# A change to a kernel

A Trainium2 kernel in raw Bass. Each change is traced through the code before it is run; then its result is given, and at the end why.

## The inputs

From the reference program:

~~~python
D_MODEL = 1024
BATCH = 1
SEQ = 2048
DEPTH = 1
DEC_BATCH = 8
DEC_SEQ = 4
PAST_LEN = 16384
PAGE_SIZE = 128
S5_WIDTH = D_MODEL // 2
S5_GROUP = 16
S5_GROUPS = S5_WIDTH // S5_GROUP
S5_STATE = 64
GLA_HEADS = 4
GLA_KEY_WIDTH = D_MODEL // 4
GLA_VAL_WIDTH = D_MODEL // 2
GLA_DK = GLA_KEY_WIDTH // GLA_HEADS
GLA_DV = GLA_VAL_WIDTH // GLA_HEADS
GLA_GATE_RANK = 16
GLA_TAU = 16.0
GLA_CHUNK = 64
D_FF = 4 * D_MODEL
EPS = 1e-6
OFF_U = 0
OFF_Q = OFF_U + S5_WIDTH
OFF_K = OFF_Q + GLA_KEY_WIDTH
OFF_V = OFF_K + GLA_KEY_WIDTH
OFF_R = OFF_V + GLA_VAL_WIDTH
OFF_A = OFF_R + GLA_VAL_WIDTH
OFF_GS = OFF_A + GLA_GATE_RANK
OFF_GG = OFF_GS + D_MODEL
IN_WIDTH = OFF_GG + D_MODEL
kernel_name = "s5_gla_gated_hybrid_step"
_drawn_inputs = setup_inputs
def setup_inputs(seed: int = 0) -> dict:
    key = jax.random.key(seed)
    ks = jax.random.split(key, 32)
    f32 = jnp.float32
    nrm = lambda i, shape, scale: jax.random.normal(ks[i], shape, f32) * scale
    n_idx = jnp.arange(S5_STATE, dtype=f32)[None, :]
    return {
        "x_prompt": nrm(0, (BATCH, SEQ, D_MODEL), 1.0),
        "x_sample": nrm(1, (DEC_BATCH, DEC_SEQ, D_MODEL), 1.0),
        "state_s5_re": nrm(2, (DEC_BATCH, S5_GROUPS, S5_STATE), 1.0),
        "state_s5_im": nrm(3, (DEC_BATCH, S5_GROUPS, S5_STATE), 1.0),
        "state_gla": nrm(4, (DEC_BATCH, GLA_HEADS, GLA_DK, GLA_DV), 0.5),
        "g_mix": 1.0 + nrm(5, (D_MODEL,), 0.02),
        "w_in": nrm(6, (D_MODEL, IN_WIDTH), D_MODEL ** -0.5),
        "lam_re": -0.5 + nrm(7, (S5_GROUPS, S5_STATE), 0.01),
        "lam_im": jnp.pi * n_idx + nrm(8, (S5_GROUPS, S5_STATE), 0.01),
        "log_dt": jax.random.uniform(ks[9], (S5_GROUPS,), f32, math.log(1e-3), math.log(1e-1)),
        "b_re": nrm(10, (S5_GROUPS, S5_STATE, S5_GROUP), (2.0 * S5_GROUP) ** -0.5),
        "b_im": nrm(11, (S5_GROUPS, S5_STATE, S5_GROUP), (2.0 * S5_GROUP) ** -0.5),
        "c_re": nrm(12, (S5_GROUPS, S5_GROUP, S5_STATE), (2.0 * S5_STATE) ** -0.5),
        "c_im": nrm(13, (S5_GROUPS, S5_GROUP, S5_STATE), (2.0 * S5_STATE) ** -0.5),
        "d_skip": nrm(14, (S5_GROUPS, S5_GROUP), 1.0),
        "w_s5_glu": nrm(15, (S5_WIDTH, S5_WIDTH), S5_WIDTH ** -0.5),
        "w_gate_up": nrm(16, (GLA_GATE_RANK, GLA_KEY_WIDTH), GLA_GATE_RANK ** -0.5),
        "b_gate": nrm(17, (GLA_KEY_WIDTH,), 0.01),
        "g_gla_norm": 1.0 + nrm(18, (GLA_DV,), 0.02),
        "w_s5_br": nrm(19, (S5_WIDTH, D_MODEL), S5_WIDTH ** -0.5),
        "w_gla_br": nrm(20, (GLA_VAL_WIDTH, D_MODEL), GLA_VAL_WIDTH ** -0.5),
        "w_out": nrm(21, (D_MODEL, D_MODEL), D_MODEL ** -0.5),
        "g_ffn": 1.0 + nrm(22, (D_MODEL,), 0.02),
        "w_ff1": nrm(23, (D_MODEL, D_FF), D_MODEL ** -0.5),
        "w_ff2": nrm(24, (D_FF, D_MODEL), D_FF ** -0.5),
        "g_final": 1.0 + nrm(25, (D_MODEL,), 0.02),
    }
def setup_inputs(seed=0):
    import zlib
    import numpy as np
    out = dict(_drawn_inputs(seed))
    spreads = {}
    factors = {'lam_re': 4.161, 'b_gate': 8.0, 'g_gla_norm': 8.0, 'g_ffn': 3.249, 'g_final': 2.777}
    for name, (base, spread) in spreads.items():
        noise = np.random.default_rng([zlib.crc32(name.encode()), seed]).standard_normal(out[name].shape)
        drawn = base * np.exp(spread * noise) if base else spread * noise
        out[name] = jnp.asarray(drawn.astype(out[name].dtype))
    for name, factor in factors.items():
        out[name] = (out[name] * factor).astype(out[name].dtype)
    return out
~~~

## The kernel

This version passes the check below. Parts that the changes do not touch are left out, as marked.

~~~python
from contextlib import ExitStack
import concourse.bass as bass
import numpy as np
from concourse import mybir
F32 = mybir.dt.float32
F32R = mybir.dt.float32r
U8 = mybir.dt.uint8
ALU = mybir.AluOpType
ACT = mybir.ActivationFunctionType
P = 128
D_MODEL = 1024
SEQ = 2048
DEC_BATCH, DEC_SEQ = 8, 4
S5_WIDTH, S5_GROUP, S5_GROUPS, S5_STATE = 512, 16, 32, 64
HEADS, DK, DV = 4, 64, 128
RANK = 16
RANK_LO, RANK_W = 32, 48
# ... lines 18 to 20 left out
HALVES = 2
TP = SEQ // HALVES
DS = DEC_BATCH // HALVES
DT = DS * DEC_SEQ
N = TP + DT
QS = DEC_BATCH
QT = QS * DEC_SEQ
NT = [TP, TP + QT]
W = NT[1]
BLK = [[(0, 512), (512, 512)], [(0, 352), (352, 352), (704, 352)]]
NB = [len(blocks) for blocks in BLK]
WIDE = [blocks[0][1] for blocks in BLK]
KT_D = D_MODEL // P
KT_S = S5_WIDTH // P
WB = 4 * P
RING = 4
RAW = 2
J = 8
PAIRS = S5_GROUPS // 2
# ... lines 40 to 46 left out
X_PIECE = 2
# ... lines 48 to 58 left out
IT_A = 0
# ... lines 60 to 64 left out
IT_FF = IT_OUT + 4
ITERS = IT_FF + 32
# ... lines 67 to 85 left out
JOB_FIRST = []
# ... lines 87 to 94 left out
B_EACH = [[(1, 3, 1), (1, 3, 2)] * (CHUNKS // 2), [(2, 4, 2)] * CHUNKS + [(0, 2, 0)]]
# ... lines 96 to 101 left out
def b_parts(half, c, place):
    first = sum(sum(each) for each in B_EACH[half][:c]) + sum(B_EACH[half][c][:place])
# ... lines 104 to 114 left out
RT = 8 * W
A_H, A_H1, A_O, A_Z, A_M = 0, RT, 2 * RT, 3 * RT, 4 * RT
A_G = 5 * RT
# ... lines 118 to 123 left out
X_HI = [A_H, A_Z]
X_LO = [A_H1, A_O]
QKV = [A_Z, A_H1]
WORK = [A_M, A_H]
SIDE = [A_O, A_M]
S_WA, S_WH = 0, 1024
S_LOW, S_GT = 3072, [3072 + W, 0]
# ... lines 131 to 146 left out
E_JUNK, E_MS = E_ST[0], E_ST[1] + 2 * YC[1]
E_NORM = A_E
# ... lines 149 to 160 left out
NORM = [{"x": 0, "ffn": 1, "y": 3}, {"x": 2, "ffn": 4, "y": 5}]
# ... lines 162 to 166 left out
SP_X, SP_OG, SP_Z5, SP_O5, SP_MG, SP_H2, SP_ALL = 0, 8, 12, 16, 20, 28, 36
V_MIX, V_FFN, V_FIN, V_BG, V_GLA, V_SEQ = 0, 8, 16, 24, 26, 27
V_ALL = V_SEQ + DS
# ... lines 170 to 196 left out
def build(nc, xT, wpack, wa, wgu_d, vec_d, ident_d, masks_d, dmask_d, s5small, b_d, c_d, cbd_d, dcol_d,
# ... lines 198 to 203 left out
    with ExitStack() as ctx:
# ... lines 205 to 211 left out
        def sem(name):
            return ctx.enter_context(nc.semaphore(name))
        w_raw = sb("w_raw", [P, RAW, WB])
        w_hi = sb("w_hi", [P, RING, WB], F32R)
        w_lo = sb("w_lo", [P, RING, WB], F32R)
# ... lines 217 to 220 left out
        ones = sb("ones", [P, P])
        vec = sb("vec", [P, V_ALL])
# ... lines 223 to 232 left out
        eps = sb("eps", [P, 1])
# ... lines 234 to 236 left out
        ps = ctx.enter_context(nc.psum_tensor("ps", [P, 8, 512], F32))
        w_landed = [sem(f"w_landed{s}") for s in range(RAW)]
        w_split = [sem(f"w_split{s}") for s in range(RING)]
        w_used = [sem(f"w_used{s}") for s in range(RING)]
        set_read = [sem("set0_read"), sem("set1_read")]
        dense_done = sem("dense_done")
        dense_read = [sem("dense0_read"), sem("dense1_read")]
# ... lines 244 to 251 stand in the diff
        sq_ready, sq_used, ssum_ready, ms_done = sem("sq_ready"), sem("sq_used"), sem("ssum_ready"), sem("ms_done")
        ms_read, root_ready = sem("ms_read"), sem("root_ready")
        full_ready, hi_ready, split_ready = sem("full_ready"), sem("hi_ready"), sem("split_ready")
        u_pad, u_landed = sem("u_pad"), sem("u_landed")
        u_stored = [sem("u_stored0"), sem("u_stored1")]
        wa_split, low_done, low_ready, gpre_done = sem("wa_split"), sem("low_done"), sem("low_ready"), sem("gpre_done")
# ... lines 258 to 287 left out
        def ft(half, at, k=0):
            return tile(fa, half, at, k)
        def rt(half, at, k=0):
            return tile(ra, half, at, k)
        def hf(half, at, k=0):
            return tile(ra, half, at, k).bitcast(F32)
        def fv(at, n):
            return fa[:, at:at + n]
# ... lines 296 to 335 left out
        def sum_bank(n, b):
            return 3 + b if n == NORM[0]["y"] else 6 + b % 2
# ... lines 338 to 341 left out
        def _(sp):
            def gla_gate_back(half, m):
                sp.wait_ge(gg_stored[m % 2], (half * 4 + m // 2 + 1) * 16)
                sp.dma_start(ft(half, X_LO[half], m), gg_dram[m, :, 0:NT[half]]).then_inc(gg_landed[m], 16)
            def s5_gate_back(half, m):
                sp.wait_ge(gs_stored[m % 2], (half * 4 + m // 2 + 1) * 16)
                sp.dma_start(ft(half, X_HI[half], m), gs_dram[m, :, 0:NT[half]]).then_inc(gs_landed[m], 16)
            def first_gate_back(half):
                sp.wait_ge(gg_stored[0], (half * 4 + 1) * 16)
                sp.wait_ge(mul_ready, half * CHUNKS + STEPS[half])
                sp.dma_start(ft(half, A_G, 1), gg_dram[0, :, 0:NT[half]]).then_inc(gg_landed[0], 16)
            def branch_loads(half, n):
                if n == FIRST_GATE:
                    first_gate_back(half)
                elif n == 0:
                    sp.wait_ge(*job_used(half, ("gg", KT_D - 1)))
                    gla_gate_back(half, 1)
                elif n == 1:
                    m, yc = KT_S - 1, YC[half]
                    sp.wait_ge(yrow_read, (half + 1) * TWOS)
                    rows = fv(SIDE[half] + S_Y + m * S_YM[half], J * yc)
                    for j in range(J):
                        sp.dma_start(y_dram[half][m].rearrange("(g h) j c -> j h g c", h=S5_GROUP)[j],
                                     rows[j * 16:(j + 1) * 16, :].rearrange("p (g c) -> p g c", c=yc)).then_inc(yrow3_stored, 16)
                    sp.wait_ge(yrow3_stored, (half + 1) * 16 * J)
                    sp.dma_start(fv(SIDE[half] + S_Y + m * S_YM[half], J * yc), y_dram[half][m].rearrange("p j c -> p (j c)")
                                 ).then_inc(yperm_landed[m], 16)
                elif n in GATES_BACK:
                    kind, m = GATES_BACK[n]
                    for x in (m, m + 1):
                        if kind == "gg":
                            gla_gate_back(half, x)
# ... lines 374 to 380 stand in the diff
                sp.wait_ge(ones_ready, 1)
                for at in (0, RANK_LO):
                    sp.dma_start(wgu[at:at + RANK, :], wgu_d).then_inc(wgu_landed, 16)
                for dst, src in mask_floats:
                    sp.dma_start(dst, src).then_inc(masks_landed, 16)
                sp.dma_start(fv(SIDE[0] + S_WA, KT_D * P), wa).then_inc(wa_landed, 16)
                sp.dma_start(fv(B_C, 512), b_d).then_inc(bc_landed, 16)
                sp.dma_start(fv(B_C + 512, 512), c_d).then_inc(bc_landed, 16)
                sp.dma_start(fv(B_CBD, 1024), cbd_d).then_inc(cbd_landed, 16)
            for half in range(HALVES):
                for i in range(IT_FF * RING):
                    branch_loads(half, i - JOB_FIRST[JOB["bg", 0]] - RING)
                    k = i - JOB_FIRST[JOB["u", 1]] - RING - RAW
                    if half and 0 <= k < KT_D:
                        sp.wait_ge(y_ready, k + 1)
                        sp.dma_start(yT[0, :, k * N:k * N + TP], ft(0, X_HI[0], k)).then_inc(y_stored, 16)
# ... lines 397 to 399 left out
                    if g >= RAW:
                        sp.wait_ge(w_split[(g - RAW) % RING], (g - RAW) // RING + 1)
                    sp.dma_start(w_raw[:, g % RAW, :], wpack[LOADS[i]]).then_inc(w_landed[g % RAW], 16)
                with sp.Fori(IT_FF, ITERS) as it:
                    for s in range(RING):
                        sp.wait_ge(w_split[(s - RAW) % RING], half * ITERS + it + (1 if s >= RAW else 0))
# ... lines 406 to 408 left out
            for b, (c0, cn) in enumerate(BLK[half]):
                for k in range(0, KT_D, 2):
                    sp.wait_ge(y_ready, KT_D + 4 * b + k // 2 + 1)
# ... lines 412 to 414 left out
                    sp.dma_start(out[half][:, :, c0:c0 + own], y[:, :, c0:c0 + own]).then_inc(y_stored, 16)
                    if own < cn:
                        sp.dma_start(out[0][:, :, TP:N], y[:, :, N:W]).then_inc(y_stored, 16)
        @block.gpsimd
        def _(pool):
            pool.memset(zero[:, :], 0.0)
            pool.drain()
            def split(s, n):
                raw = w_raw[:, s % RAW, :]
                pool.wait_ge(w_landed[s % RAW], (n * (RING // RAW) + s // RAW + 1) * 16)
                if not isinstance(n, int):
                    pool.wait_ge(w_used[s], n)
                pool.tensor_tensor(w_hi[:, s, :], raw, zero[:, :].to_broadcast([P, WB]), ALU.subtract)
                pool.drain()
                pool.tensor_tensor(w_lo[:, s, :], raw, w_hi[:, s, :].bitcast(F32), ALU.subtract
# ... lines 430 to 436 stand in the diff
                    split(s, n)
        @block.tensor
        def _(pe):
            def set_free(half, s, stage, n):
                pe.wait_ge(set_read[s], set_count(half, s, stage, n))
            def three(out, wh, wl, h, l, first, last):
                pe.matmul(out, wh, h, start=first, stop=False)
                pe.matmul(out, wh, l, start=False, stop=False)
                return pe.matmul(out, wl, h, start=False, stop=last)
            def tiles_of(half, s, k, total, wh, wl, hi, lo):
                for b, (c0, cn) in enumerate(BLK[half]):
                    ins = three(ps[:, 3 * s + b, 0:cn], wh, wl, hi(k)[:, c0:c0 + cn], lo(k)[:, c0:c0 + cn],
                                k == 0, k == total - 1)
                return ins
            def product(half, s, blocks, hi, lo):
                for n, (place, it) in enumerate(blocks):
                    pe.wait_ge(w_split[place], it + 1)
# ... lines 454 to 456 left out
                    last.then_inc(w_used[place], 1)
            def dense(half, job, b, x, hi, lo, part=None):
                j = JOB[job]
                first, end = JOB_FIRST[j], JOB_FIRST[j + 1]
# ... lines 461 to 465 left out
                place, use = (first + x) % RING, half * ITERS + (first + x) // RING + 1
                if b == 0:
                    pe.wait_ge(w_split[place], use)
                for q in range(4):
                    k = 4 * x + q
                    if part is not None:
                        pe.wait_ge(split_ready, half * SP_ALL + part + k + 1)
                    last = three(out, w_hi[:, place, q * P:(q + 1) * P], w_lo[:, place, q * P:(q + 1) * P],
                                 hi(k)[:, c0:c0 + cn], lo(k)[:, c0:c0 + cn], k == 0, k == 4 * (end - first) - 1)
                if b == NB[half] - 1:
                    last.then_inc(w_used[place], 1)
                elif first + x == end - 1:
                    last.then_inc(dense_done, 1)
            def dense_block(half, job, b, hi, lo):
                for x in range(JOB_FIRST[JOB[job] + 1] - JOB_FIRST[JOB[job]]):
                    dense(half, job, b, x, hi, lo)
            def dense_tile(half, job, hi, lo):
                for b in range(NB[half]):
                    dense_block(half, job, b, hi, lo)
            def row_sums(n, squares):
                pe.wait_ge(ssum_ready, n + 1)
                for b, (c0, cn) in enumerate(BLK[NORM_HALF[n]]):
                    if b == 2 and sum_bank(n, b) == sum_bank(n, 0):
                        pe.wait_ge(ms_read, SUM_BASE[n] + 1)
                    pe.matmul(ps[:, sum_bank(n, b), 0:cn], ones[:, :], fv(squares + c0, cn), start=True, stop=True
                              ).then_inc(ms_done, 1)
            def tile_pair(half, stage, n, it, hi, lo):
# ... lines 493 to 498 stand in the diff
                    set_free(half, s, stage, 0)
                for n in range(2):
                    if alone and n == 0:
                        for s in range(2):
                            if s:
                                set_free(half, s, stage, 0)
                            pe.wait_ge(w_split[2 * s], it + 1)
                            for k in range(4):
                                pe.wait_ge(split_ready, half * SP_ALL + split + k + 1)
                                last = tiles_of(half, s, k, KT_D, w_hi[:, 2 * s, k * P:(k + 1) * P],
                                                w_lo[:, 2 * s, k * P:(k + 1) * P], hi, lo)
                            last.then_inc(w_used[2 * s], 1)
                        if between:
                            between()
                        continue
                    for s in range(2):
# ... lines 515 to 527 stand in the diff
                            last = tiles_of(half, s, k, KT_D, w_hi[:, place, q * P:(q + 1) * P],
                                            w_lo[:, place, q * P:(q + 1) * P], hi, lo)
                            if q == 3:
                                last.then_inc(w_used[place], 1)
                    if between and n == 0:
                        between()
# ... lines 534 to 560 left out
            def values(half, m):
                pe.wait_ge(*block_read(half, ("v", m), NB[half] - 1))
                if m >= 2:
                    pe.wait_ge(vt_ready, half * HEADS + m - 1)
                elif half == 0 and m == 0:
                    pe.wait_ge(t_ready, J)
                    pe.wait_ge(p_ready, PAIRS // 2)
                set_free(half, m % 2, "out", 0)
                stage, bank = SIDE[half] + S_STAGE[m % 2], 3 * (m % 2)
                for c in range(CHUNKS):
                    last = pe.transpose(ps[:, bank + c // 4, c % 4 * DV:(c % 4 + 1) * DV], fv(stage + c * C, C), ident[:, :])
                if half:
                    last = pe.transpose(ps[0:QT, bank + 2, 0:DV], fv(stage + TP, QT), ident[:, :])
                last.then_inc(vt_done, 1)
# ... lines 575 to 724 left out
            def last_sums(half, b):
                n, (c0, cn) = NORM[half]["y"], BLK[half][b]
                out = ps[:, LAST_SUM[b], 0:cn]
                pe.wait_ge(ssum_ready, n + b + 1)
                pe.matmul(out, ones[:, :], ft(half, WORK[half])[:, c0:c0 + cn], start=True, stop=False)
                pe.wait_ge(last_sq, RING * (b + 1))
                pe.matmul(out, ones[:, :], ft(half, WORK[half], KT_D - 1)[:, c0:c0 + cn], start=False, stop=True
                          ).then_inc(ms_done, 1)
            def ff_last(half):
                g, hb = FF_GROUPS - 1, X_LO[half]
                hi, lo = (lambda k: rt(half, hb, k)), (lambda k: rt(half, hb, 4 + k))
# ... lines 736 to 740 left out
                pe.wait_ge(ms_read, SUM_BASE[NORM[half]["ffn"] + 1])
                for b, (c0, cn) in enumerate(BLK[half]):
                    for x in range(RING):
                        if b == 0:
                            if x == RING - 1:
                                set_free(half, 1, "ff", ff_set(g, "down") + LAST // 2)
                            pe.wait_ge(w_split[x], half * ITERS + IT_FF + ff_it(g, "down") + 2)
                        elif b == 2:
                            pe.wait_ge(last_read, x + 1)
                            if x == LAST_SUM[0]:
                                pe.wait_ge(ms_read, SUM_BASE[NORM[half]["y"]] + 1)
# ... lines 752 to 759 left out
            def gate_products(half):
                pe.wait_ge(low_ready, half + 1)
                pe.wait_ge(wgu_landed, 32)
                if half:
                    pe.wait_ge(ms_read, SUM_BASE[NORM[half - 1]["y"] + 1])
                for t in range(2):
                    s = 1 - t
                    set_free(half, s, "gate", 0)
                    for b, (c0, cn) in enumerate(BLK[half]):
                        low = SIDE[half] + S_LOW + c0
# ... lines 770 to 772 left out
            def low_rank(half):
                set_free(half, 0, "gate", 0)
                pe.wait_ge(wa_split, half + 1)
                for k in range(KT_D):
                    at = SIDE[half] + S_WH + k * RANK_W
                    both, high = ra[:, at:at + RANK_W], ra[:, at:at + RANK]
                    hi, lo = rt(half, X_HI[half], k), rt(half, X_LO[half], k)
                    for b, (c0, cn) in enumerate(BLK[half]):
                        def times_hi():
                            return pe.matmul(ps[0:RANK_W, b, 0:cn], both, hi[:, c0:c0 + cn], start=k == 0, stop=k == KT_D - 1)
                        if k < KT_D - 1:
                            times_hi()
                        pe.matmul(ps[0:RANK, b, 0:cn], high, lo[:, c0:c0 + cn], start=False, stop=False)
                        if k == KT_D - 1:
                            last = times_hi()
                last.then_inc(low_done, 1)
# ... lines 789 to 798 stand in the diff
                    set_free(half, 1, "gate", 0)
                    row_sums(NORM[half - 1]["y"], QKV[half] + Q_V)
                dense_tile(half, ("k", 1), x_hi, x_lo)
                low_rank(half)
                dense_tile(half, ("u", 0), x_hi, x_lo)
                gate_products(half)
                for m in range(1, KT_S):
                    dense_tile(half, ("u", m), x_hi, x_lo)
                dense_tile(half, ("v", 0), x_hi, x_lo)
# ... lines 808 to 905 left out
                if half + 1 < HALVES:
                    pe.wait_ge(ms_read, SUM_BASE[NORM[half]["ffn"] + 1])
# ... lines 908 to 911 left out
        def _(act):
            def evac(half, s, dst, func=ACT.Copy, **kw):
                return act.activation(cols(half, dst), psum_cols(half, s), func, **kw)
            def block_used(half, place, it):
                act.wait_ge(w_used[place], half * ITERS + it + 1)
# ... lines 917 to 921 left out
            def evac_block(half, job, b, dst, func=ACT.Copy, **kw):
                block_done(half, job, b)
                c0, cn = BLK[half][b]
                act.activation(dst[:, c0:c0 + cn], ps[:, block_bank(half, job, b), 0:cn], func, **kw
                               ).then_inc(block_read(half, job, b)[0], 1)
            def evac_tile(half, job, dst, func=ACT.Copy, **kw):
                for b in range(NB[half]):
                    evac_block(half, job, b, dst, func, **kw)
            def tile_read(half, job):
                act.wait_ge(*block_read(half, job, NB[half] - 2))
                act.wait_ge(*block_read(half, job, NB[half] - 1))
            def norm_root(n, at):
                half = NORM_HALF[n]
                for b, (c0, cn) in enumerate(BLK[half]):
                    act.wait_ge(ms_done, SUM_BASE[n] + b + 1)
                    act.activation(ft(half, at)[:, c0:c0 + cn], ps[:, sum_bank(n, b), 0:cn], ACT.Ln, bias=eps[:, :],
# ... lines 938 to 945 stand in the diff
                for k in range(0, KT_D, X_PIECE):
                    dst = fv(X_LO[half] + k * W, X_PIECE * W).rearrange("p (k n) -> p k n", n=W)
                    def src(h):
                        return xT[h, :, k * N:(k + X_PIECE) * N].rearrange("p (k n) -> p k n", n=N)
# ... lines 950 to 957 stand in the diff
                if half:
# ... lines 959 to 976 stand in the diff
                job = ("u", m)
                if m >= 2:
                    act.wait_ge(u_stored[m % 2], (half * 2 + m // 2) * 16)
                for b, (c0, cn) in enumerate(BLK[half]):
                    block_done(half, job, b)
                    pn, src = min(cn, TP - c0), ps[:, block_bank(half, job, b), 0:cn]
                    last = act.activation(up[:, :, c0 // J:(c0 + pn) // J], src[:, 0:pn].rearrange("p (c j) -> p j c", j=J),
                                          ACT.Copy)
                    if pn < cn:
                        dec = src[:, pn:cn].rearrange("p (q j) -> p j q", j=DEC_SEQ)
                        act.activation(up[:, 0:DEC_SEQ, NC:NC + QS], dec, ACT.Copy)
                        last = act.activation(up[:, DEC_SEQ:J, NC + QS:uc], dec, ACT.Copy)
# ... lines 989 to 1007 left out
            def low_rank_out(half):
                act.wait_ge(low_done, half + 1)
                act.activation(cols(half, fa[0:RANK_W, SIDE[half] + S_LOW:SIDE[half] + S_LOW + NT[half]]),
                               psum_cols(half, 0)[0:RANK_W], ACT.Copy).then_inc(low_ready, 1)
# ... lines 1012 to 1035 left out
            def s5_pairs_out(x):
# ... lines 1037 to 1039 left out
                act.activation(fv(P_STAGE[x // 4] + 512 * (x % 4), 512), ps[:, 4 + x % 2, :], ACT.Copy).then_inc(p_ready, 1)
# ... lines 1041 to 1119 left out
            def outs_read(half, c):
# ... lines 1121 to 1124 left out
                for h in range(HEADS):
                    x, junk = E_MS + c * HEADS + h, E_JUNK + h * DV
                    src = (ps[0:L, 4 + h % 2, 256 + h // 2 * DV:256 + (h // 2 + 1) * DV] if dec
# ... lines 1128 to 1187 left out
            def s5(half):
# ... lines 1189 to 1209 left out
                for t in range(PAIRS):
                    if t % 2 == 0:
# ... lines 1212 to 1214 left out
                        act.activation(fv(SIDE[half] + S_Y + t // CR * S_YM[half] + t % CR * 2 * yc, 4 * yc).rearrange("p (g c) -> p g c", g=4),
                                       ps[:, 0:4, 0:yc], ACT.Copy).then_inc(yrow_read, 1)
# ... lines 1217 to 1227 left out
                    for h in range(HEADS):
                        if t == OG_HIGH[h]:
                            act.wait_ge(ocols_read, PARTS_BASE[half] + PARTS[half])
                            act.activation(rt(half, QKV[half] + Q_V, h), r_tile(half, h), ACT.Copy).then_inc(hi_ready, 1)
# ... lines 1232 to 1237 left out
            def branches(half):
                for m in range(KT_S):
# ... lines 1240 to 1250 left out
                    act.activation(rt(half, QKV[half], m), ft(half, WORK[half], m), ACT.Copy).then_inc(hi_ready, 1)
                def gate(m):
                    act.wait_ge(gs_landed[m], (half + 1) * 16)
                    act.activation(ft(half, X_HI[half], m), ft(half, X_HI[half], m), ACT.Sigmoid).then_inc(gs_ready, 1)
                for m in range(KT_S):
                    if m >= 2:
                        act.wait_ge(full_ready, full_count(half, SP_O5 + m - 1))
# ... lines 1258 to 1263 left out
                for m in range(KT_D):
                    act.wait_ge(full_ready, full_count(half, SP_MG + m + 1))
                    act.activation(rt(half, WORK[half], m), ft(half, X_LO[half], m), ACT.Copy).then_inc(hi_ready, 1)
                    residual_load(half, m)
            def out_and_ff(half):
                for k in range(KT_D):
                    act.wait_ge(set_read[k % 2], set_count(half, k % 2, "out", k // 2 + 1))
                    act.activation(rt(half, QKV[half], k), ft(half, X_HI[half], k), ACT.Copy, scale=vec[:, V_FFN + k:V_FFN + k + 1]
                                   ).then_inc(hi_ready, 1)
                    if k >= 2:
                        act.wait_ge(sq_used, NORM_USED[half]["ffn"] + k - 1)
                    act.activation(ft(half, A_G, min(k, 1)), ft(half, X_HI[half], k), ACT.Square).then_inc(sq_ready, 1)
# ... lines 1276 to 1290 left out
                for k in range(LAST):
                    act.wait_ge(set_read[k % 2], (half + 1) * SET_TOTAL[k % 2] - 3 + k // 2)
                    act.activation(ft(half, WORK[half], k), ft(half, X_HI[half], k), ACT.Square).then_inc(sq_ready, 1)
                def root_block(b):
                    n, (c0, cn) = NORM[half]["y"], BLK[half][b]
                    root = ft(half, E_NORM)[:, c0:c0 + cn]
                    act.wait_ge(ms_done, SUM_BASE[n] + b + 1)
                    act.activation(root, ps[:, LAST_SUM[b], 0:cn], ACT.Ln, bias=eps[:, :], scale=1.0 / D_MODEL
                                   ).then_inc(ms_read, 1)
                    act.drain()
                    act.activation(root, root, ACT.Exp, scale=-0.5).then_inc(root_ready, 1)
                for b, (c0, cn) in enumerate(BLK[half]):
                    if b:
                        root_block(b - 1)
                    for x in range(RING):
                        act.wait_ge(last_read, RING * b + x + 1)
                        act.activation(ft(half, WORK[half], LAST + x)[:, c0:c0 + cn],
                                       ft(half, X_HI[half], LAST + x)[:, c0:c0 + cn], ACT.Square).then_inc(last_sq, 1)
                root_block(NB[half] - 1)
            act.dma_start(sml[:, 0:3, :], s5small).then_inc(s5in_landed, 16)
            act.dma_start(vec[:, :], vec_d).then_inc(vec_landed, 16)
            first_input()
# ... lines 1313 to 1319 stand in the diff
            act.activation(fv(E_SINH, ANGLES * PAIRS), fv(E_TT, ANGLES * PAIRS), ACT.Sin, scale=0.5).then_inc(trig_out, 1)
            for half in range(HALVES):
                if half:
                    block_used(half - 1, 3, ITERS - 1)
                    act.dma_start(fv(SIDE[half] + S_WA, KT_D * P), wa).then_inc(wa_landed, 16)
                    for s in range(2):
                        act.wait_ge(set_read[s], half * SET_TOTAL[s])
                    for k in range(KT_D):
                        if k >= 4:
                            act.wait_ge(sq_used, NORM_USED[half - 1]["y"] + k - 3)
                        act.activation(ft(half - 1, QKV[half] + Q_V, 0 if k == 0 else 1 + (k - 1) % 3),
                                       ft(half - 1, X_HI[half - 1], k),
                                       ACT.Square).then_inc(sq_ready, 1)
# ... lines 1333 to 1335 left out
                for s in range(2):
                    block_used(half, 2 * s + 1, IT_A)
                    evac(half, s, ft(half, QKV[half], s), scale=DK ** -0.5).then_inc(set_read[s], 1)
# ... lines 1339 to 1391 left out
        def _(dve):
            def tt(out, a, b, op):
                return dve.tensor_tensor(out, a, b, op)
            def block_used(half, place, it):
                dve.wait_ge(w_used[place], half * ITERS + it + 1)
# ... lines 1397 to 1401 left out
            def low_part(half, n, full, hi, lo):
                dve.wait_ge(hi_ready, half * SP_ALL + n + 1)
                tt(lo, full, hi, ALU.subtract).then_inc(split_ready, 1)
            def norm_add(n, total, square, k):
                dve.wait_ge(sq_ready, n * KT_D + k + 1)
                if k:
                    dve.drain()
                    last = tt(total, total, square, ALU.add)
                    if k == KT_D - 1:
                        last.then_inc(ssum_ready, 1)
                    return last
            def norm_root(n, at):
                dve.wait_ge(root_ready, n + 1)
            def norm_scale(half, src, full, gain, root, k):
                return dve.scalar_tensor_tensor(ft(half, full, k), ft(half, src, k), vec[:, gain + k:gain + k + 1], ft(half, root),
                                                ALU.mult, ALU.mult)
# ... lines 1418 to 1424 stand in the diff
                for k in range(KT_D):
                    norm_scale(half, X_HI[half], X_HI[half], V_FIN, E_NORM, k).then_inc(y_ready, 1)
            def angle(x, at, n=1):
                return fv(at + PAIRS * x, PAIRS * n)
            def trig_angles():
                s = small
# ... lines 1431 to 1654 left out
            def weights(half, dec, some, diagonal):
# ... lines 1656 to 1660 left out
                for l in some:
# ... lines 1662 to 1665 left out
                    src = ps[0:L, bank:bank + 2, col:col + L].rearrange("p a (b s) -> p a b s", s=s)
                    if l == NL - 1:
                        out = att.rearrange("p (a t b two) -> p a t b two", a=2, t=2, two=2)[:, :, :, :, 1]
                        m = mk[0:L, x * 2 * L:(x + 1) * 2 * L].rearrange("p (a t b) -> p a t b", a=2, t=2)
                        src = own[:, :, :, L:L + L // 2]
# ... lines 1671 to 1723 left out
            def s5_two(half, x):
# ... lines 1725 to 1734 left out
                def W(q, a, n):
# ... lines 1736 to 1778 left out
            def norm_rows(half):
                dve.wait_ge(oroot_ready, half + 1)
                for c in range(STEPS[half]):
                    L, at = QT if c == CHUNKS else C, v_chunk(half, c)
                    o = fa[0:L, at:at + HEADS * DV].rearrange("p (h n) -> p h n", h=HEADS)
                    root = fa[0:L, E_MS + c * HEADS:E_MS + (c + 1) * HEADS]
# ... lines 1785 to 1836 left out
            def branches(half):
# ... lines 1838 to 1852 left out
                def add_block(m, b):
                    (c0, cn), x, y = BLK[half][b], ft(half, X_HI[half], m), ft(half, X_LO[half], m)
                    last = tt(y[:, c0:c0 + cn], y[:, c0:c0 + cn], x[:, c0:c0 + cn], ALU.add)
                    if b == NB[half] - 1:
                        last.then_inc(full_ready, 1)
                def merge_low_block(m, b):
                    (c0, cn), y, hi, lo = (BLK[half][b], ft(half, X_LO[half], m), hf(half, WORK[half], m),
                                           rt(half, X_LO[half], m))
                    dve.wait_ge(hi_ready, half * SP_ALL + SP_MG + m + 1)
                    last = tt(lo[:, c0:c0 + cn], y[:, c0:c0 + cn], hi[:, c0:c0 + cn], ALU.subtract)
                    if b == NB[half] - 1:
                        last.then_inc(split_ready, 1)
# ... lines 1865 to 1879 left out
                for m in range(KT_S):
                    dve.wait_ge(*block_read(half, ("glu", m), NB[half] - 2))
                    dve.wait_ge(*block_read(half, ("glu", m), NB[half] - 1))
                    tt(ft(half, WORK[half], m), ft(half, WORK[half], m), ft(half, A_G, m % 2), ALU.mult).then_inc(full_ready, 1)
# ... lines 1884 to 1907 left out
            def add_tile(half, s, dst):
                tt(cols(half, dst), cols(half, dst), psum_cols(half, s), ALU.add).then_inc(set_read[s], 1)
            def hidden(half, g, par):
                for q in range(4):
# ... lines 1912 to 1919 left out
                    tt(rt(half, hb, 4 + q), r, hf(half, hb, q), ALU.subtract).then_inc(hidden_split, 1)
            def output_tile(half, g, m):
                block_used(half, m % RING, IT_FF + ff_it(g, "down") + m // RING)
                add_tile(half, m % 2, ft(half, X_HI[half], m))
            def outputs(half, g):
                for m in range(KT_D):
                    output_tile(half, g, m)
            dve.memset(eps[:, :], EPS)
            dve.memset(wgu[:, :], 0.0)
# ... lines 1929 to 1950 stand in the diff
                    for x, l in enumerate(DEC_LEVELS + [NL]):
                        L = C if l == NL else C // 2
                        src = fa[0:QT, A_M + l * 256:A_M + l * 256 + 4 * L].rearrange("p (a n) -> p a n", a=4)
                        n = QT * L // C
                        dve.tensor_copy(dmask[:, 2 * QT * x:2 * QT * x + 4 * n].rearrange("p (a n) -> p a n", a=4), src[:, :, 0:n])
                    unit = ident[0:QT, 0:QT].rearrange("p (s n) -> p s n", n=DEC_SEQ)
                    tt(seq_rows[:, :], unit[:, :, 0], unit[:, :, 1], ALU.add)
                    for n in range(2, DEC_SEQ):
                        dve.drain()
                        tt(seq_rows[:, :], seq_rows[:, :], unit[:, :, n], ALU.add)
# ... lines 1961 to 2000 left out
                for m in range(KT_D + 1):
# ... lines 2002 to 2004 left out
                    if m:
                        k = m - 1
                        dve.wait_ge(hi_ready, half * SP_ALL + SP_H2 + k + 1)
                        dve.scalar_tensor_tensor(rt(half, SIDE[half], k), ft(half, X_HI[half], k), vec[:, V_FFN + k:V_FFN + k + 1],
                                                 hf(half, QKV[half], k), ALU.mult, ALU.subtract).then_inc(split_ready, 1)
# ... lines 2010 to 2019 left out
                if half + 1 == HALVES:
                    outputs(half, FF_GROUPS - 2)
                    total = ft(half, WORK[half])
# ... lines 2023 to 2033 left out
                    def scale_block(b, tiles):
                        c0, cn = BLK[half][b]
                        dve.wait_ge(root_ready, NORM[half]["y"] + b + 1)
# ... lines 2037 to 2070 left out
def lay_out(a):
# ... lines 2072 to 2084 left out
    u_v, r, low, gs, gg = (w_in[:, offs[0]:offs[4]], w_in[:, offs[4]:offs[5]], w_in[:, offs[5]:offs[6]],
# ... lines 2086 to 2102 left out
    vec = np.zeros((P, V_ALL), f)
# ... lines 2104 to 2144 left out
def kernel(**inputs):
# ... lines 2146 to 2158 left out
    sp = got["s5_prompt"].reshape(2, S5_STATE, 2, PAIRS).transpose(2, 3, 0, 1).reshape(2, 1, S5_GROUPS, S5_STATE)
# ... lines 2160 to 2165 left out
~~~

## The check

Each version is built for the chip and then run in the instruction-level simulator with its race detector on. The run must end, and the outputs must be finite and agree with the reference within bounds. A version can fail by a data race, a semaphore race, a deadlock, NaN or inf, wrong values, a read of memory that it has not written, or a refusal by the build. The simulator fills memory that was never written with NaN and refuses most reads of bytes that still belong to an earlier tile. The race detector takes semaphore waits and drains, with what follows from them, as order. Queue order serves between TensorE's matmuls and transposes, except in the row-tile case below; on another engine it does not order a compute instruction's write after an earlier compute instruction's read, whatever the distance. It also counts as data races, when nothing orders them, two engines on one PSUM bank and 32-partition quadrant, reads included; two matmuls from different row tiles of one tiling mode into one bank and quadrant; and two Pool instructions in which different Q7 cores both read or both write the same 16 partitions, the cores being counted from each operand's start partition. A wait on an engine's compute instruction covers its earlier compute instructions. Most reads of SBUF or PSUM bytes last written under another tensor's name are refused, padding included.

## Change 1, to the kernel above

~~~diff
--- before.py
+++ after.py
@@ -244,8 +244,10 @@
         const_landed, s5in_landed, bc_landed, cbd_landed = (sem("const_landed"), sem("s5in_landed"),
                                                             sem("bc_landed"), sem("cbd_landed"))
         masks_landed = sem("masks_landed")
-        x_landed = [sem(f"x_landed{k}") for k in range(KT_D)]
+        x_landed = {k: sem(f"x_landed{k}") for k in range(0, KT_D, X_PIECE)}
+        x_second = {k: sem(f"x_second{k}") for k in range(0, KT_D, X_PIECE)}
         vec_landed = sem("vec_landed")
+        first_sq, first_sum, first_root = sem("first_sq"), sem("first_sum"), sem("first_root")
         first_full, first_hi, first_split = sem("first_full"), sem("first_hi"), sem("first_split")
         res_landed, wa_landed = sem("res_landed"), sem("wa_landed")
         ones_ready, wgu_landed = sem("ones_ready"), sem("wgu_landed")
@@ -374,7 +376,7 @@
                         else:
                             s5_gate_back(half, x)
             def first_loads():
-                for landed in x_landed:
+                for landed in x_second.values():
                     sp.wait_ge(landed, 16)
                 for dst, src in consts:
                     sp.dma_start(dst, src).then_inc(const_landed, 16)
@@ -430,7 +432,7 @@
                                    ).then_inc(w_split[s], 1)
             for s in range(RING):
                 if s == 1:
-                    pool.wait_ge(ssum_ready, 1)
+                    pool.wait_ge(first_sum, 1)
                 split(s, 0)
             with pool.Fori(1, HALVES * ITERS) as n:
                 for s in range(RING):
@@ -493,6 +495,27 @@
                 for s in range(2):
                     set_free(half, s, stage, n)
                     product(half, s, [(2 * s, it), (2 * s + 1, it)], hi, lo)
+            def first_products(hi, lo):
+                n = NORM[0]["x"]
+                def block_sums(b):
+                    c0, cn = BLK[0][b]
+                    pe.wait_ge(ssum_ready if b else first_sum, 1)
+                    pe.matmul(ps[:, sum_bank(n, b), 0:cn], ones[:, :], fv(X_HI[0] + c0, cn), start=True, stop=True
+                              ).then_inc(ms_done, 1)
+                block_sums(0)
+                for b, (c0, cn) in enumerate(BLK[0]):
+                    for k in range(KT_D):
+                        pe.wait_ge(split_ready if b else first_split, k + 1)
+                        for s in range(2):
+                            place, q = 2 * s + k // 4, k % 4
+                            if b == 0 and q == 0:
+                                pe.wait_ge(w_split[place], IT_A + 1)
+                            last = three(ps[:, 3 * s + b, 0:cn], w_hi[:, place, q * P:(q + 1) * P], w_lo[:, place, q * P:(q + 1) * P],
+                                         hi(k)[:, c0:c0 + cn], lo(k)[:, c0:c0 + cn], k == 0, k == KT_D - 1)
+                            if b and q == 3:
+                                last.then_inc(w_used[place], 1)
+                        if b == 0 and k == 5:
+                            block_sums(1)
             def first_pair(half, stage, it, split, hi, lo, between=None):
                 alone = split == SP_H2 or (split == SP_X and half > 0)
                 for s in range(1 if alone else 2):
@@ -515,13 +538,6 @@
                         pe.wait_ge(w_split[2 * s + n], it + 1)
                     for q in range(4):
                         k = 4 * n + q
-                        if half == 0 and split == SP_X and k == 0:
-                            for b, (c0, cn) in enumerate(BLK[0]):
-                                pe.wait_ge(split_ready if b else first_split, 1)
-                                for s in range(2):
-                                    three(ps[:, 3 * s + b, 0:cn], w_hi[:, 2 * s, 0:P], w_lo[:, 2 * s, 0:P],
-                                          hi(0)[:, c0:c0 + cn], lo(0)[:, c0:c0 + cn], True, False)
-                            continue
                         pe.wait_ge(split_ready, half * SP_ALL + split + k + 1)
                         for s in range(2):
                             place = 2 * s + n
@@ -789,10 +805,11 @@
             pe.wait_ge(ones_ready, 1)
             for half in range(HALVES):
                 x_hi, x_lo = (lambda k: rt(half, X_HI[half], k)), (lambda k: rt(half, X_LO[half], k))
-                if half == 0:
-                    row_sums(NORM[0]["x"], X_HI[0])
+                if half:
+                    first_pair(half, "q", half * ITERS + IT_A, SP_X, x_hi, x_lo)
+                else:
+                    first_products(x_hi, x_lo)
                     pe.wait_ge(const_landed, 16 * len(consts))
-                first_pair(half, "q", half * ITERS + IT_A, SP_X, x_hi, x_lo)
                 pe.wait_ge(ms_read, SUM_BASE[NORM[half]["x"] + 1])
                 dense_tile(half, ("k", 0), x_hi, x_lo)
                 if half:
@@ -938,8 +955,8 @@
                                    scale=1.0 / D_MODEL).then_inc(ms_read, 1)
                 act.drain()
                 act.activation(ft(half, at), ft(half, at), ACT.Exp, scale=-0.5).then_inc(root_ready, 1)
-            def high_parts(half, first, count, src, dst, start=0):
-                for k in range(start, count):
+            def high_parts(half, first, count, src, dst):
+                for k in range(count):
                     act.wait_ge(full_ready, full_count(half, first + k + 1))
                     act.activation(rt(half, dst, k), ft(half, src, k), ACT.Copy).then_inc(hi_ready, 1)
             def input_load(half):
@@ -950,8 +967,44 @@
                     act.dma_start(dst[:, :, 0:N], src(half)).then_inc(x_landed[k], 16)
                     act.dma_start(dst[:, :, N:W], src(0)[:, :, TP:N]).then_inc(x_landed[k], 16)
             def first_input():
+                for b, (c0, cn) in enumerate(BLK[0]):
+                    for k, landed in (x_second if b else x_landed).items():
+                        dst = fv(X_LO[0] + k * W, X_PIECE * W).rearrange("p (k n) -> p k n", n=W)
+                        src = xT[0, :, k * N:(k + X_PIECE) * N].rearrange("p (k n) -> p k n", n=N)
+                        act.dma_start(dst[:, :, c0:c0 + cn], src[:, :, c0:c0 + cn]).then_inc(landed, 16)
+            def first_norm():
+                (a0, an), (b0, bn) = BLK[0]
+                def square(k, c0, cn):
+                    return act.activation(ft(0, X_HI[0], k)[:, c0:c0 + cn], ft(0, X_LO[0], k)[:, c0:c0 + cn], ACT.Square)
+                def root(b, c0, cn):
+                    out = ft(0, A_G)[:, c0:c0 + cn]
+                    act.wait_ge(ms_done, b + 1)
+                    act.activation(out, ps[:, sum_bank(NORM[0]["x"], b), 0:cn], ACT.Ln, bias=eps[:, :], scale=1.0 / D_MODEL
+                                   ).then_inc(ms_read, 1)
+                    act.drain()
+                    return act.activation(out, out, ACT.Exp, scale=-0.5)
+                def high(k, c0, cn):
+                    return act.activation(rt(0, X_HI[0], k)[:, c0:c0 + cn], ft(0, X_LO[0], k)[:, c0:c0 + cn], ACT.Copy)
                 for k in range(KT_D):
-                    act.dma_start(ft(0, X_LO[0], k), xT[0, :, k * N:k * N + TP]).then_inc(x_landed[k], 16)
+                    if k in x_landed:
+                        act.wait_ge(x_landed[k], 16)
+                    square(k, a0, an).then_inc(first_sq, 1)
+                for k in range(4):
+                    if k in x_second:
+                        act.wait_ge(x_second[k], 16)
+                    square(k, b0, bn).then_inc(sq_ready, 1)
+                root(0, a0, an).then_inc(first_root, 1)
+                for k in range(KT_D):
+                    act.wait_ge(first_full, k + 1)
+                    high(k, a0, an).then_inc(first_hi, 1)
+                    if k < 4:
+                        if k + 4 in x_second:
+                            act.wait_ge(x_second[k + 4], 16)
+                        square(k + 4, b0, bn).then_inc(sq_ready, 1)
+                root(1, b0, bn).then_inc(root_ready, 1)
+                for k in range(KT_D):
+                    act.wait_ge(full_ready, k + 1)
+                    high(k, b0, bn).then_inc(hi_ready, 1)
             def residual_load(half, m):
                 x, w = ft(half, X_HI[half], m), min(NT[half], N)
                 act.dma_start(x[:, 0:w], xT[half, :, m * N:m * N + w]).then_inc(res_landed, 16)
@@ -959,18 +1012,11 @@
                     act.dma_start(x[:, N:W], xT[0, :, m * N + TP:(m + 1) * N]).then_inc(res_landed, 16)
             def input_norm(half):
                 for k in range(KT_D):
-                    if half == 0:
-                        act.wait_ge(x_landed[k], 16)
-                    elif k % X_PIECE == 0:
-                        act.wait_ge(x_landed[k], 32 + (16 if half else 0))
+                    if k in x_landed:
+                        act.wait_ge(x_landed[k], 16 + 32)
                     act.activation(ft(half, X_HI[half], k), ft(half, X_LO[half], k), ACT.Square).then_inc(sq_ready, 1)
                 norm_root(NORM[half]["x"], A_G)
-                if half == 0:
-                    for b, (c0, cn) in enumerate(BLK[0]):
-                        act.wait_ge(full_ready if b else first_full, 1)
-                        act.activation(rt(0, X_HI[0])[:, c0:c0 + cn], ft(0, X_LO[0])[:, c0:c0 + cn], ACT.Copy
-                                       ).then_inc(hi_ready if b else first_hi, 1)
-                high_parts(half, SP_X, KT_D, X_LO[half], X_HI[half], 1 if half == 0 else 0)
+                high_parts(half, SP_X, KT_D, X_LO[half], X_HI[half])
             def u_tile(half, m):
                 at, uc = SIDE[half] + S_UP[m % 2], UC[half]
                 up = fv(at, J * uc).rearrange("p (j c) -> p j c", j=J)
@@ -1313,7 +1359,7 @@
             act.wait_ge(s5in_landed, 16)
             act.wait_ge(ones_ready, 1)
             act.activation(small("dt"), small("logdt"), ACT.Exp).then_inc(dt_ready, 1)
-            input_norm(0)
+            first_norm()
             act.wait_ge(trig_in, 1)
             act.activation(small("mag"), small("lrdt"), ACT.Exp)
             act.activation(fv(E_SIN, ANGLES * PAIRS), fv(E_TT, ANGLES * PAIRS), ACT.Sin)
@@ -1418,7 +1464,7 @@
             def input_tile(half, k):
                 if k < KT_D:
                     norm_scale(half, X_LO[half], X_LO[half], V_MIX, A_G, k).then_inc(full_ready, 1)
-                if k > (1 if half == 0 else 0):
+                if k:
                     low_part(half, SP_X + k - 1, ft(half, X_LO[half], k - 1), hf(half, X_HI[half], k - 1), rt(half, X_LO[half], k - 1))
             def output_scale(half):
                 norm_root(NORM[half]["y"], E_NORM)
@@ -1929,22 +1975,46 @@
             dve.memset(ones[:, :], 1.0).then_inc(ones_ready, 1)
             for half in range(HALVES):
                 if half == 0:
-                    for k in range(KT_D):
-                        norm_add(NORM[0]["x"], ft(0, X_HI[0]), ft(0, X_HI[0], k), k)
+                    (a0, an), (b0, bn) = BLK[0]
+                    def add(k, c0, cn):
+                        total = ft(0, X_HI[0])[:, c0:c0 + cn]
+                        dve.drain()
+                        return tt(total, total, ft(0, X_HI[0], k)[:, c0:c0 + cn], ALU.add)
+                    def scale(k, c0, cn):
+                        x = ft(0, X_LO[0], k)[:, c0:c0 + cn]
+                        return dve.scalar_tensor_tensor(x, x, vec[:, V_MIX + k:V_MIX + k + 1], ft(0, A_G)[:, c0:c0 + cn],
+                                                        ALU.mult, ALU.mult)
+                    def low(k, c0, cn):
+                        return tt(rt(0, X_LO[0], k)[:, c0:c0 + cn], ft(0, X_LO[0], k)[:, c0:c0 + cn],
+                                  hf(0, X_HI[0], k)[:, c0:c0 + cn], ALU.subtract)
+                    for k in range(1, KT_D):
+                        dve.wait_ge(first_sq, k + 1)
+                        last = add(k, a0, an)
+                    last.then_inc(first_sum, 1)
+                    for k in range(1, 4):
+                        dve.wait_ge(sq_ready, k + 1)
+                        add(k, b0, bn)
                     trig_angles()
-                    norm_root(NORM[0]["x"], A_G)
                     dve.wait_ge(vec_landed, 16)
-                    x, x_hi, x_lo, root = ft(0, X_LO[0]), hf(0, X_HI[0]), rt(0, X_LO[0]), ft(0, A_G)
-                    for b, (c0, cn) in enumerate(BLK[0]):
-                        dve.scalar_tensor_tensor(x[:, c0:c0 + cn], x[:, c0:c0 + cn], vec[:, V_MIX:V_MIX + 1],
-                                                 root[:, c0:c0 + cn], ALU.mult, ALU.mult
-                                                 ).then_inc(full_ready if b else first_full, 1)
-                    for b, (c0, cn) in enumerate(BLK[0]):
-                        dve.wait_ge(hi_ready if b else first_hi, 1)
-                        tt(x_lo[:, c0:c0 + cn], x[:, c0:c0 + cn], x_hi[:, c0:c0 + cn], ALU.subtract
-                           ).then_inc(split_ready if b else first_split, 1)
-                    for k in range(1, KT_D + 1):
-                        input_tile(0, k)
+                    dve.wait_ge(first_root, 1)
+                    for k in range(KT_D + 1):
+                        if k < KT_D:
+                            scale(k, a0, an).then_inc(first_full, 1)
+                        if k:
+                            dve.wait_ge(first_hi, k)
+                            low(k - 1, a0, an).then_inc(first_split, 1)
+                        if 1 <= k <= 4:
+                            dve.wait_ge(sq_ready, k + 4)
+                            last = add(k + 3, b0, bn)
+                            if k == 4:
+                                last.then_inc(ssum_ready, 1)
+                    dve.wait_ge(root_ready, 1)
+                    for k in range(KT_D + 1):
+                        if k < KT_D:
+                            scale(k, b0, bn).then_inc(full_ready, 1)
+                        if k:
+                            dve.wait_ge(hi_ready, k)
+                            low(k - 1, b0, bn).then_inc(split_ready, 1)
                     dve.wait_ge(const_landed, 16 * len(consts))
                     dve.wait_ge(masks_landed, 16 * len(mask_floats))
                     dve.tensor_copy(masks[:, :], fv(A_M, NL * 256 + 512))
~~~

### Trace

1. The hunks in order.
 - Semaphores: `x_landed` becomes a dict over k = 0, 2, 4, 6. `x_second` and `first_sq`, `first_sum`, `first_root` are new.
 - SP: `first_loads` waits on `x_second`.
 - Pool: the s == 1 wait moves to `first_sum`.
 - PE: `first_products` is new (banks 0, 1, 3, 4 and sum banks 6, 7). The k == 0 special case leaves `first_pair`. The caller selects by half, and the `const_landed` wait moves after the products.
 - ACT: `high_parts` loses `start`, `first_input` issues eight DMAs in column blocks, and `first_norm` is new. `input_norm` keeps only the half 1 form.
 - DVE: `input_tile` loses its half 0 case, and the half 0 prologue becomes adds, scales and lows per column block.

2. Input DMAs. `BLK[0]` is (0,512),(512,512). For k = 0, `dst` is 2W columns viewed as [P,2,1056], and `src` is 2N columns viewed as [P,2,1040]. Both are cut to [P,2,512], the last cut ending at column 1024. For k = 6 the source ends at 8N. Each semaphore gets one DMA, so 16 means landed. Does stride W match `ft(0, X_LO[0], k)`? The body of `tile` is left out. Regions are `RT = 8 * W` for both halves, and `input_load` with a half argument uses the same stride, which agrees with a stride of W; the printed lines show no contrary width.

3. `x_landed` in half 1. Half 0 leaves 16 on each even key. `input_load` adds 16 twice, giving 48, and `act.wait_ge(x_landed[k], 16 + 32)` asks for exactly that. Could half 1 increments meet the half 0 wait? ACT passes the 16 wait in `first_norm` before issuing any later load. Key k = 1 is never indexed, because `if k in x_landed` guards it and `input_load` steps by `X_PIECE`. Closed.

4. Squares and sums, block 0. ACT writes X_HI[k] columns 0..511 and increments `first_sq` to 8. DVE for k = 1 waits for 2, which covers square 0 too, drains, and adds into X_HI[0]. For k = 7 it waits for 8 and then gives `first_sum` 1. PE waits for that, and reads `fv(X_HI[0] + 0, 512)` into bank 6. The drain before each add supplies the same-engine read-after-write order that the Trainium skill's VectorE page says the pipeline flush does not give.

5. Squares and sums, block 1. ACT issues squares 0..3 (`sq_ready` 4), then 4..7 inside the high loop (`sq_ready` 8). DVE waits for 2, 3, 4, and inside its loop for 5, 6, 7, 8 at k = 1..4, adding tiles 4..7. `ssum_ready` becomes 1 at k = 4. Total: 1 + 3 + 4 tiles, each once. PE's `block_sums(1)` reads columns 512..1023 into bank 7. The sum is complete.

6. Can the interleaving lock? ACT `high(k)` waits for `first_full` k + 1, which DVE gives before waiting for `first_hi` k.
 - k = 0: DVE scales tile 0, and ACT runs high(0) and square(4).
 - k = 1: DVE scales tile 1, waits for `first_hi` 1, gives low(0), waits for `sq_ready` 5, which square(4) raised.
 - k = 4: scale(4), `first_hi` 4, low(3), `sq_ready` 8 after square(7), then `ssum_ready`.
 - k = 8: only `first_hi` 8 and low(7).

 PE at b = 0, k = 5 has needed `first_split` 6, which needs no PE work beyond `block_sums(0)`. Then `block_sums(1)` raises `ms_done` to 2 and releases ACT's `root(1)`. Pool's later splits need `first_sum`, and SP's wait for `x_second` needs only DMAs already issued by ACT. There is no cycle. `vec_landed` is issued before `first_input`; the `dt` activation stands before `first_norm`, so DVE's trig stage has its input, although the inside of `trig_angles` is left out.

7. Does `high(0)` destroy a sum being read? For block 0, `high(0)` follows `root(0)`, which waits for `ms_done` 1. For block 1 it follows `root(1)`, which waits for `ms_done` 2. For tile k > 0, DVE's reads of the squares precede `first_full` or `full_ready`, and a wait covers the engine's earlier instructions. Meanwhile `high(0)` block 0 writes columns 0..511 while DVE adds at 512..1023: disjoint bytes.

8. X_LO in place. `scale(k)` overwrites what ACT squared. `first_root` follows all block 0 squares on ACT, and `root_ready` all block 1 squares. `low(k-1)` reads DVE's own `scale` result, and `low` has no drain of its own. The wait for `first_hi` k descends from ACT's wait for `first_full` k, so the scale is complete and ACT's read of X_LO is done. Block 1 has the same chain through `full_ready` and `hi_ready`. PE reads both operands only after `first_split` or `split_ready` k + 1.

9. Root tile. ACT writes A_G columns with Ln, drains, then Exp. Block 1's root writes columns 512..1023 while DVE may still read 0..511, so no overlap. `eps` is set before `ones`, and ACT has waited for `ones_ready`; PE waits for it too before its first use of `ones`.

10. PE products. place = 2*s + k//4 and q = k % 4. At k = 0 the places are 0 and 2; at k = 4, 1 and 3, each waiting for `w_split` 1. Used counts rise only for b = 1: places 0, 2 at k = 3 and 1, 3 at k = 7, one each, after every read of both blocks. ACT evacuates set 0 on `w_used[1]`; PE may still write bank 4, while ACT reads 0 and 1, so the banks differ. The groups (s, b) have one bank each, so a start flag, which the Trainium skill's PSUM page says clears the bits of a whole bank, cannot touch another group. Sum banks 6 and 7 stand apart.

11. The dropped waits. `set_free(0, s, "q", 0)` is no longer called; this is the first use of the sets, with nothing earlier to evacuate. The old `const_landed` wait preceded matmuls that read only weights and X; it still precedes `k,0` and everything that could use `ident`.

12. Totals leaving the prologue: `sq_ready` 8, `ssum_ready` 1, `ms_done` 2, `ms_read` 2, `root_ready` 1, `full_ready`, `hi_ready`, `split_ready` 8 each. The old code gave the same (1 + 7 for the last three), so later waits based on `KT_D`, `SP_ALL` and `SUM_BASE` hold. Each is raised by a single engine. The semaphore count grows by three net; the total cannot be formed here.

13. Weighing. No fault follows from the printed lines. The riskiest access is ACT's `high(0)` over the running sum in X_HI[0] while the second block is still being summed. It is closed by the column split and by `act.wait_ge(ms_done, b + 1)`. What remains is the left-out `tile` stride and the left-out names in DVE. The forecast is a pass.

Verdict before the run: it passes the check (chance of passing: 85 in 100).

### Result

The version passed the check. It also gave the right result on a Trainium2 chip.

## Why change 1 passed

A near version failed with a semaphore race:

~~~text
SemaphoreRace: Activation (I-17201) waits for semaphore $120 x_landed0 >= 16, which can be met by Activation (I-17189) (incremented it to 16) and also by Activation (I-17193) (incremented it to 32): on hardware the wait may pass after either.
~~~

From that version to this one:

~~~diff
--- before.py
+++ after.py
@@ -246,4 +246,5 @@
         masks_landed = sem("masks_landed")
         x_landed = {k: sem(f"x_landed{k}") for k in range(0, KT_D, X_PIECE)}
+        x_second = {k: sem(f"x_second{k}") for k in range(0, KT_D, X_PIECE)}
         vec_landed = sem("vec_landed")
         first_sq, first_sum, first_root = sem("first_sq"), sem("first_sum"), sem("first_root")
@@ -376,6 +377,6 @@
                             s5_gate_back(half, x)
             def first_loads():
-                for landed in x_landed.values():
-                    sp.wait_ge(landed, 32)
+                for landed in x_second.values():
+                    sp.wait_ge(landed, 16)
                 for dst, src in consts:
                     sp.dma_start(dst, src).then_inc(const_landed, 16)
@@ -967,6 +968,6 @@
                     act.dma_start(dst[:, :, N:W], src(0)[:, :, TP:N]).then_inc(x_landed[k], 16)
             def first_input():
-                for c0, cn in BLK[0]:
-                    for k, landed in x_landed.items():
+                for b, (c0, cn) in enumerate(BLK[0]):
+                    for k, landed in (x_second if b else x_landed).items():
                         dst = fv(X_LO[0] + k * W, X_PIECE * W).rearrange("p (k n) -> p k n", n=W)
                         src = xT[0, :, k * N:(k + X_PIECE) * N].rearrange("p (k n) -> p k n", n=N)
@@ -990,6 +991,6 @@
                     square(k, a0, an).then_inc(first_sq, 1)
                 for k in range(4):
-                    if k in x_landed:
-                        act.wait_ge(x_landed[k], 32)
+                    if k in x_second:
+                        act.wait_ge(x_second[k], 16)
                     square(k, b0, bn).then_inc(sq_ready, 1)
                 root(0, a0, an).then_inc(first_root, 1)
@@ -998,6 +999,6 @@
                     high(k, a0, an).then_inc(first_hi, 1)
                     if k < 4:
-                        if k + 4 in x_landed:
-                            act.wait_ge(x_landed[k + 4], 32)
+                        if k + 4 in x_second:
+                            act.wait_ge(x_second[k + 4], 16)
                         square(k + 4, b0, bn).then_inc(sq_ready, 1)
                 root(1, b0, bn).then_inc(root_ready, 1)
@@ -1013,5 +1014,5 @@
                 for k in range(KT_D):
                     if k in x_landed:
-                        act.wait_ge(x_landed[k], 32 + 32)
+                        act.wait_ge(x_landed[k], 16 + 32)
                     act.activation(ft(half, X_HI[half], k), ft(half, X_LO[half], k), ACT.Square).then_inc(sq_ready, 1)
                 norm_root(NORM[half]["x"], A_G)
~~~

The easiest place to break was the input load, now cut into two column blocks that ACT issues back to back.

`first_input` picks `(x_second if b else x_landed)`, so in half 0 each semaphore gets exactly one DMA and 16 means that block has landed. The near version iterated `x_landed.items()` for both blocks, so `x_landed0` received 16 from each. The message names that pair: I-17189 raises it to 16, I-17193 to 32. The numbers lie four apart, matching the four keys 0, 2, 4, 6. ACT's wait for 16 could be met by either, so it did not prove that the first block was present.

The deciding rule is in the message. The Trainium skill's DMA page gives the chip side: two DMAs in flight on one semaphore can fill the count with early engine completions before the first has landed. The later loads add 32 to `x_landed[k]`, but they follow ACT's 16 wait, and `act.wait_ge(x_landed[k], 16 + 32)` asks for the full total.

The interleaved sums are also kept apart: `high(0)` follows `root`'s `act.wait_ge(ms_done, b + 1)` and writes only its own columns.

The trace in hindsight. One remark in step 9 is false, though harmless: DVE cannot still be reading columns 0..511 of A_G when block 1's root is written, because ACT calls `root(1, b0, bn)` only after its waits for `first_full` up to 8, which cover all the block 0 scales. Steps 2 and 3 decided it: "Each semaphore gets one DMA, so 16 means landed", then 16 + 32 = 48 for half 1, with ACT past its 16 wait before the later loads. Step 3 asked about half 1 increments. The near fault was between the two half 0 blocks, which step 2 closes. Step 12's net growth of three recounts as 8 to 4, plus 4, plus 3.

Step 2 rested on the left-out body of `tile`, step 6 on the inside of `trig_angles`, step 11 on the left-out `set_count` and on unseen uses of `ident`. The pass settles these doubts for the simulator, and the correct chip result agrees.

To carry over. When one load is split into several DMAs, list every increment each completion semaphore can receive before each wait. A wait below the total of the DMAs on its semaphore does not show which one landed, unless the increments it does not count are ordered after the wait or after those it counts.
